# A change to a kernel

A Trainium2 kernel in raw Bass. Each change is traced through the code before it is run; then its result is given, and at the end why.

## The inputs

From the reference program:

~~~python
D_MODEL = 1024
BATCH = 1
SEQ = 256
DEPTH = 2
N_HEADS = 16
HEAD_DIM = D_MODEL // N_HEADS
N_A_LAYERS = DEPTH // 2
N_B_LAYERS = DEPTH - N_A_LAYERS
Q_BLOCK = 128
DILATED_GROUPS = ((128, 1), (512, 4), (2048, 16))
N_GROUPS = len(DILATED_GROUPS)
NUM_BUCKETS = 32
MAX_DISTANCE = 2048
D_FF = -(-8 * D_MODEL // (3 * 256)) * 256
RMS_EPS = 1e-6
NEG_INF = -1e30
kernel_name = "yoco_stickbreak_dilated_hybrid"
_drawn_inputs = setup_inputs
def setup_inputs(seed: int = 0) -> dict:
    key = jax.random.key(seed)
    ks = jax.random.split(key, 12)
    f32 = jnp.float32
    d = D_MODEL
    x = jax.random.normal(ks[0], (BATCH, SEQ, d), f32)
    norm_gains = 1.0 + 0.1 * jax.random.normal(ks[1], (DEPTH, 4, d), f32)
    w_qkv_a = jax.random.normal(ks[2], (N_A_LAYERS, d, 3 * d), f32) * d ** -0.5
    w_o_a = jax.random.normal(ks[3], (N_A_LAYERS, d, d), f32) * d ** -0.5
    g_kv = 1.0 + 0.1 * jax.random.normal(ks[4], (d,), f32)
    w_kv_b = jax.random.normal(ks[5], (d, N_GROUPS * 2 * d), f32) * d ** -0.5
    w_q_b = jax.random.normal(ks[6], (N_B_LAYERS, d, N_GROUPS * d), f32) * d ** -0.5
    w_o_b = jax.random.normal(ks[7], (N_B_LAYERS, d, d), f32) * d ** -0.5
    rel_bias = 0.5 * jax.random.normal(ks[8], (NUM_BUCKETS, N_HEADS), f32)
    w_gate_up = jax.random.normal(ks[9], (DEPTH, d, 2 * D_FF), f32) * d ** -0.5
    w_down = jax.random.normal(ks[10], (DEPTH, D_FF, d), f32) * D_FF ** -0.5
    return {"x": x, "norm_gains": norm_gains, "w_qkv_a": w_qkv_a, "w_o_a": w_o_a,
            "g_kv": g_kv, "w_kv_b": w_kv_b, "w_q_b": w_q_b, "w_o_b": w_o_b,
            "rel_bias": rel_bias, "w_gate_up": w_gate_up, "w_down": w_down}
def setup_inputs(seed=0):
    import zlib
    import numpy as np
    out = dict(_drawn_inputs(seed))
    spreads = {}
    factors = {}
    for name, (base, spread) in spreads.items():
        noise = np.random.default_rng([zlib.crc32(name.encode()), seed]).standard_normal(out[name].shape)
        drawn = base * np.exp(spread * noise) if base else spread * noise
        out[name] = __import__('jax').numpy.asarray(drawn.astype(out[name].dtype))
    for name, factor in factors.items():
        out[name] = (out[name] * factor).astype(out[name].dtype)
    return out
~~~

## The kernel

This version passes the check below. Parts that the changes do not touch are left out, as marked.

~~~python
import math
import numpy as np
import concourse.bass as bass
from concourse import mybir
from contextlib import ExitStack
D = 1024
SEQ = 256
P = 128
NT = SEQ // P
KT = D // P
NH = 16
DH = D // NH
# ... lines 13 to 18 left out
R = GROUPS[1][1]
# ... lines 20 to 22 left out
EPS = 1e-6
SCALE = DH ** -0.5
OUTSIDE = -1e30
LOWEST = -3e38
HALF = D // 2
UNIT = 2048
RAW = 3
# ... lines 30 to 36 stand in the diff
WOB0 = B0 + 6 * PAIRS
FB0 = WOB0 + 4
UNITS = FB0 + 3 * STEPS
def shape_constants():
    i = np.arange(P)
    eye = np.eye(P, dtype=np.float32)
    later = (i[:, None] > i[None, :]).astype(np.float32)
# ... lines 44 to 63 left out
def build(nc, x, norm_gains, w_qkv_a, w_o_a, g_kv, w_kv_b, w_q_b, w_o_b, rel_bias, w_gate_up, w_down,
# ... lines 65 to 69 left out
    qkv_dram = w_qkv_a[0].rearrange("(k p) (c n) -> p c k n", p=P, c=3)
# ... lines 71 to 77 left out
    with ExitStack() as ctx:
        def sb(name, shape, dt=F32):
            return ctx.enter_context(nc.sbuf_tensor(name, shape, dt))
        def sem(name):
            return ctx.enter_context(nc.semaphore(name))
        bands = [bass.AP(bias_rows.tensor, bias_rows.offset + 2 * RUN * r,
                         [[(2 * R - 1) * 2 * RUN, NH], [1, RUN], [2 * RUN, R], [1, RUN]]) for r in range(R)]
        raw = sb("raw", [P, RAW, UNIT])
        w_hi = sb("w_hi", [P, CUT, UNIT], F32R)
        w_lo = sb("w_lo", [P, CUT, UNIT], F32R)
        xt = sb("xt", [P, 2, KT, SEQ], F32R)
# ... lines 89 to 93 left out
        gains = sb("gains", [P, 9 * KT])
# ... lines 95 to 101 left out
        def carve(n, at=None):
            end[0] = (end[0] if at is None else at) + n
            assert end[0] <= WORK
            return work[:, end[0] - n:end[0]]
        gain_in = carve(P, 0)
        select_in = carve(R * 2 * RUN)
        rel_in = carve(NH)
        mask_in = carve(NG * 2 * P)
        bias_out = carve(R * 2 * RUN)
        WA = 3 * P
        qa = carve(SEQ)
        ka = carve(SEQ)
        va = carve(NT * 2 * P).rearrange("p (t n) -> p t n", t=NT)
        later = carve(P)
        strict = carve(P)
        at = end[0]
        ell, spl, arg, wts = (carve(2 * WA).rearrange("p (h n) -> p h n", h=2) for _ in range(4))
        in_xkv = [xkv[:, n, :, :].rearrange("p k s -> p (k s)") for n in range(2)]
# ... lines 120 to 125 stand in the diff
        silu = carve(NT * FC).rearrange("p (t n) -> p t n", t=NT)
        hid = carve(NT * FC).rearrange("p (t n) -> p t n", t=NT)
        qb = carve(NG * SEQ, 0).rearrange("p (g n) -> p g n", g=NG)
        kb = carve(NG * SEQ).rearrange("p (g n) -> p g n", g=NG)
        vb = [carve(NT * NG * P).rearrange("p (t n) -> p t n", t=NT) for _ in range(2)]
        prob = [carve(NT * WB) for _ in range(2)]
        turned = prob
        both_bias = carve(SEQ + WB + 2 * WB)
        bias = [both_bias[:, (SEQ + WB) * b:(SEQ + WB) * b + 2 * WB] for b in range(2)]
        band = carve(NT * SEQ).rearrange("p (t s) -> p t s", t=NT)
        own_band = carve(RUN).rearrange("p (o n) -> p o n", o=1)
        whole = carve(SEQ)
        low = ob[:, :, :].rearrange("p t n -> p (t n)")
        def column(first):
            return lambda n, t: stat[:, first + NT * n + t:first + NT * n + t + 1]
        x_sq, x_rs, h_sq0, h_sq1, h_rs = (column(8 * c) for c in range(5))
        h_sq = (h_sq0, h_sq1)
        peak, npeak, total, inv = (stat[:, 40 + 4 * c:44 + 4 * c] for c in range(4))
        ps = ctx.enter_context(nc.psum_tensor("ps", [P, 8 * 512], F32))
        def bank(b, lo=0, n=512):
            return ps[:, 512 * b + lo:512 * b + lo + n]
        def two_heads(b, n):
            return bank(b, 0, 2 * n).rearrange("p (h n) -> p h n", h=2)
        def banks(b, m, n):
# ... lines 150 to 156 stand in the diff
        eye_in, ones_in, later_in, strict_in, gain_in_s, bias_in, mask_in_s = (sem(n) for n in (
            "eye_in", "ones_in", "later_in", "strict_in", "gain_in", "bias_in", "mask_in"))
        post_in, band_in, bias_stored, out_stored = (sem(n) for n in (
            "post_in", "band_in", "bias_stored", "out_stored"))
        zeros_made = sem("zeros_made")
        gain_done, gain_made, bias_done, bias_out_made, mask_made, expo_made = (sem(n) for n in (
            "gain_done", "gain_made", "bias_done", "bias_out_made", "mask_made", "expo_made"))
        x_made, delta_made, xsq_made, hsq_made, xrs_made, hrs_made, mean_made = (sem(n) for n in (
            "x_made", "delta_made", "xsq_made", "hsq_made", "xrs_made", "hrs_made", "mean_made"))
        xt_done, xt_hi, xt_made, diag_made, rows_done, rows_made = (sem(n) for n in (
            "xt_done", "xt_hi", "xt_made", "diag_made", "rows_done", "rows_made"))
        acc_done = sem("acc_done")
        ot_hi, ot_made = sem("ot_hi"), sem("ot_made")
        z_done, r_done, pva_done = (sem(n) for n in ("z_done", "r_done", "pva_done"))
        qka_made, va_made, abs_made, exp_made, ell_made = (sem(n) for n in (
            "qka_made", "va_made", "abs_made", "exp_made", "ell_made"))
        spl_made, spl_masked, spl_hi, spl_cut_made, arg_made, stay_made, wts_made, wts_masked = (sem(n) for n in (
            "spl_made", "spl_masked", "spl_hi", "spl_cut_made", "arg_made", "stay_made", "wts_made", "wts_masked"))
        exact_made = sem("exact_made")
        job_done, qkb_made, vb_made, q1_done = (sem(n) for n in ("job_done", "qkb_made", "vb_made", "q1_done"))
        block_done, low_made, low_used = (sem(n) for n in ("block_done", "low_made", "low_used"))
        bias_made, s_done, sum_made, peak_made, prob_made, inv_made, norm_made, pt_done, pt_made, pvb_done = (
            sem(n) for n in ("bias_made", "s_done", "sum_made", "peak_made", "prob_made", "inv_made", "norm_made",
                             "pt_done", "pt_made", "pvb_done"))
        up0_done, silu_made, hid_made, ht_done, ht_hi, ht_made = (sem(n) for n in (
            "up0_done", "silu_made", "hid_made", "ht_done", "ht_hi", "ht_made"))
        block = ctx.enter_context(nc.Block())
        def query_a(p):
            return A0 + (3 * p + 1 if p else 0)
        def value_a(h):
            return A0 + (3 * h if h else 2)
        def size(s):
            return KT * P if s < WOA0 else 4 * NG * P if B0 <= s < WOB0 else UNIT
        def parts(s):
            if B0 <= s < WOB0:
                return NG
            first = FA0 if s < B0 else FB0
            n = s - first
# ... lines 195 to 198 left out
        def store(queue, t, half, r):
            cols = slice(HALF * half, HALF * half + HALF)
            queue.dma_start(by_residue(out[0])[2 * t + r][:, cols], xn[RUN * r:RUN * r + RUN, t, cols]
                            ).then_inc(out_stored, 16)
        BLOCK_BANK = (0, 1, 2, 3, 2, 3)
        def hidden_at(i):
            return slice(2, 4) if i == STEPS - 1 else slice(0, 2)
# ... lines 206 to 209 left out
        def x_turned(n, t, k):
            if n == 2:
                return 8 + 4 * t + k // 2 + 1
            return (4 if n == 1 else 16) + 2 * t + k // 4 + 1
        @block.sync
        def _(sp):
            def load(s, j, shape, src):
# ... lines 217 to 222 stand in the diff
                                 ).then_inc(landed[s % RAW], 16)
            def query_key_a(p, j, cs=range(2)):
                for c in cs:
                    load(query_a(p) + c, j, lambda r: r.rearrange("p (k n) -> p k n", k=KT),
                         qkv_dram[:, c, :, ds(j * (2 * P) + p * P, P)])
            def half_values_a(h, j):
                k4, cols = slice(4 * (h % 2), 4 * (h % 2) + 4), ds(j * (2 * P) + h // 2 * (2 * P), 2 * P)
                load(value_a(h), j, lambda r: r.rearrange("p (k n) -> p k n", k=4), qkv_dram[:, 2, k4, cols])
            def step_a(p, j):
                query_key_a(p, j)
                half_values_a(p + 1, j)
            def pair_b(p, j):
                for n, c in enumerate((2, 1, 0) if p == 0 else (0, 1, 2)):
                    for half in range(2):
                        k4, cols = slice(4 * half, 4 * half + 4), ds(j * P + p * P, P)
                        load(B0 + 6 * p + 2 * n + half, j,
                             lambda r: r.rearrange("p (k g n) -> p k g n", k=4, g=NG),
                             q_dram[:, k4, :, cols] if c == 0 else kv_dram[:, c - 1, k4, :, cols])
# ... lines 241 to 246 left out
            def swiglu(l, s0):
                gate_up(l, s0, 0, 0)
                with sp.Fori(0, (STEPS - 1) // 2) as j:
                    for i in (1, 2):
                        gate_up(l, s0 + 3 * i - 1, i, j)
                        two_rows(s0 + 3 * i + 1, j, down_dram[l][:, ds(j * 4 + 2 * (i - 1), 2), :])
                two_rows(s0 + 3 * STEPS - 1, 0, down_dram[l][:, 2 * STEPS - 2:2 * STEPS, :])
# ... lines 254 to 263 stand in the diff
            sp.dma_start(rel_in[0:BUCKETS, :], rel_bias).then_inc(bias_in, 16)
            sp.dma_start(later, square[:, 1, :]).then_inc(later_in, 16)
            sp.dma_start(strict, square[:, 2, :]).then_inc(strict_in, 16)
            half_values_a(1, 0)
            sp.dma_start(mask_in, mask).then_inc(mask_in_s, 16)
            with sp.Fori(0, 3) as j:
                step_a(1, j)
                step_a(2, j)
            query_key_a(PAIRS - 1, 0)
            for u in range(4):
                two_rows(WOA0 + u, 0, wo_dram[0][:, 2 * u:2 * u + 2, :])
            sp.wait_ge(xt_done, 4)
            sp.wait_ge(xsq_made, NT)
            for r in range(R):
                sp.dma_start(xn[RUN * (r % 2):RUN * (r % 2) + RUN, r // 2, :], by_residue(x[0])[r]).then_inc(x_again, 16)
            swiglu(0, FA0)
            pair_b(0, 0)
            with sp.Fori(0, PAIRS - 1) as j:
# ... lines 282 to 285 left out
            for t in range(NT):
                for half in range(2):
                    sp.wait_ge(x_made, 6 * NT + 2 * t + half + 1)
                    store(sp, t, half, 0)
                    if t == 0:
                        store(sp, t, half, 1)
            sp.wait_ge(out_stored, 64 * NT)
        @block.gpsimd
        def _(pool):
# ... lines 295 to 319 left out
            for t in range(NT):
                inst = pool.tensor_scalar(ob[:, t, :], eye[:, :], x_rs(0, t), None, ALU.mult)
# ... lines 322 to 368 left out
        def _(act):
            def hi(s, j=0):
                act.wait_ge(landed[s % RAW], j * (16 * (parts(s) + parts(s + RAW))) + arrived(s))
                if s >= CUT:
                    act.wait_ge(w_used, j * 6 + (s - CUT + 1))
                act.activation(w_hi[:, s % CUT, 0:size(s)], raw[:, s % RAW, 0:size(s)], ACT.Copy
                               ).then_inc(hi_made, 1)
            def square_h(b, t, last, halves=range(2)):
                for half in halves:
# ... lines 378 to 381 left out
                    else:
                        act.wait_ge(*((acc_done, 2 * b + 2) if half == 0 else (w_used, last + 1)))
                        act.wait_ge(hsq_made, 2 * NT * b + 1 + half)
                    cols = slice(HALF * half, HALF * half + HALF)
                    act.activation(squares[:, cols], ps[:, D * t + HALF * half:D * t + HALF * half + HALF], ACT.Square,
                                   scale=D ** -0.5, accum_out=h_sq[half](b, t)).then_inc(hsq_made, 1)
# ... lines 388 to 392 left out
            def cut_x(n, t, first_bank, dst, gain, ks=range(KT)):
                for k in ks:
                    if k % 4 == 0:
                        act.wait_ge(xt_done, x_turned(n, t, k))
                    act.activation(dst[:, 0, k, P * t:P * t + P], bank(first_bank + k // 4, P * (k % 4), P), ACT.Copy,
                                   scale=gains[:, KT * gain + k:KT * gain + k + 1]).then_inc(xt_hi, 1)
            def cut_xkv(t, ks=range(KT)):
                for k in ks:
                    if k % 2 == 0:
                        act.wait_ge(xt_done, x_turned(2, t, k))
                    act.activation(xkv[:, 0, k, P * t:P * t + P], x_block(k, t), ACT.Copy,
                                   scale=gains[:, KT * 8 + k:KT * 8 + k + 1]).then_inc(xt_hi, 1)
            def cut_xq():
                for k in range(KT):
                    act.activation(xt[:, 0, k, :], x_block(k, 0, NT), ACT.Copy, scale=gains[:, KT * 4 + k:KT * 4 + k + 1]
                                   ).then_inc(xt_hi, NT)
# ... lines 409 to 421 left out
            def attend_a(a, j, between):
# ... lines 423 to 427 left out
                act.activation(ell, ell, ACT.Exp, scale=-1.0).then_inc(exp_made, 1)
                act.wait_ge(exp_made, j * 2 + a + 1)
                act.activation(ell, ell, ACT.Ln, bias=1.0).then_inc(ell_made, 1)
                if a % 2 == 0:
                    act.wait_ge(w_used, j * 6 + value_a(a + 1) + 1)
# ... lines 433 to 437 left out
                act.activation(spl_cut[0], spl, ACT.Copy).then_inc(spl_hi, 1)
# ... lines 439 to 442 left out
            def attend_b(a, j, hh):
                act.wait_ge(peak_made, j * 4 + 2 * a + hh + 1)
                for t in range(NT):
                    c, cols = 2 * hh + t, slice(WB * t, WB * t + WB)
                    inst = act.activation(prob[hh][:, cols], prob[hh][:, cols], ACT.Exp, bias=npeak[:, c:c + 1],
                                          accum_out=total[:, c:c + 1])
                inst.then_inc(prob_made, 1)
            def transposed_b(a, j, hh):
                act.wait_ge(pt_done, j * 4 + 2 * a + hh + 1)
                act.activation(turned[hh], ps[:, 512 * (4 + 2 * hh):512 * (4 + 2 * hh) + NT * WB], ACT.Copy
                               ).then_inc(pt_made, 1)
            def low_b(p, j, n):
                if n % 3 == 2:
                    act.wait_ge(w_used, j * 12 + B0 + 6 * p + 2 * (n // 3) + 2)
# ... lines 457 to 460 left out
                act.activation(low, bank(BLOCK_BANK[n], SEQ, SEQ), ACT.Copy).then_inc(low_made, 1)
            def value_b(p, j, t):
# ... lines 463 to 466 left out
                else:
                    act.wait_ge(w_used, j * 12 + B0 + 6 * p + 6 if p else B0 + 2)
# ... lines 469 to 471 left out
                even, odd = slice(0, RUN), slice(RUN, P)
                act.activation(v[even, 0:2], src[even, 0:2], ACT.Copy, scale=x_rs(2, t)[even])
                act.activation(v[odd, 0:3:2], src[odd, 0:3:2], ACT.Copy, scale=x_rs(2, t)[odd])
                act.activation(v[odd, 1], src[even, 2], ACT.Copy, scale=x_rs(2, t)[even])
                act.activation(v[even, 2], src[odd, 1], ACT.Copy, scale=x_rs(2, t)[odd]).then_inc(vb_made, 1)
# ... lines 477 to 501 left out
            def silu_of(l, s, i, j, t):
                if t == 0:
                    act.wait_ge(up0_done, j * 2 + l * STEPS + i + 1)
                else:
                    act.wait_ge(w_used, j * 6 + s + 2)
                if i >= 1:
                    act.wait_ge(hid_made, j * 4 + 2 * (l * STEPS + i - 1) + t + 1)
                act.activation(silu[:, t, :], bank(4 + t, 0, FC), ACT.Silu, scale=x_rs(2 * l + 1, t)
# ... lines 510 to 518 left out
            def swiglu(l, s0, last_units):
# ... lines 520 to 522 left out
                    if t == 0:
                        hi(s0 + 4)
                swiglu_step(l, s0, 1, 0, range(s0 + 5, s0 + 8))
                with act.Fori(0, (STEPS - 3) // 2) as j:
                    for i in (2, 3):
                        swiglu_step(l, s0, i, j, range(s0 + 3 * i + 2, s0 + 3 * i + 5))
                swiglu_step(l, s0, STEPS - 1, 0, last_units)
# ... lines 530 to 555 stand in the diff
                    act.wait_ge(later_in, 16)
                    act.wait_ge(ones_in, 16)
                    act.activation(later_r, later, ACT.Copy)
                    act.activation(ones_r, ones[:, :], ACT.Copy).then_inc(exact_made, 1)
            def step_a(a, j):
                s = A0 + 3 * a + 7
                attend_a(a, j, [lambda: (hi(s, j), hi(s + 1, j)), lambda: hi(s + 2, j)])
            step_a(0, 0)
            act.preload_act_table_set("natural_log_exp_and_others")
            with act.Fori(0, 2) as j:
                step_a(1, j)
                step_a(2, j)
            step_a(PAIRS - 3, 0)
# ... lines 569 to 592 left out
            with act.Fori(0, 2) as j:
# ... lines 594 to 611 left out
        def _(dve):
            def lo(s, j=0):
                dve.wait_ge(hi_made, j * 6 + s + 1)
                n, c = size(s), s % CUT
                dve.tensor_tensor(w_lo[:, c, 0:n], raw[:, s % RAW, 0:n], w_hi[:, c, 0:n].bitcast(F32), ALU.subtract
                                  ).then_inc(lo_made, 1)
            def cut_x(n, t, first_bank, dst, gain, ks=range(KT)):
                for k in ks:
                    if k % 4 == 0:
                        dve.wait_ge(xt_hi, KT * n + k + 4)
                    dve.scalar_tensor_tensor(dst[:, 1, k, P * t:P * t + P], bank(first_bank + k // 4, P * (k % 4), P),
                                             gains[:, KT * gain + k:KT * gain + k + 1],
                                             dst[:, 0, k, P * t:P * t + P].bitcast(F32), ALU.mult, ALU.subtract
                                             ).then_inc(xt_made, 1)
            def cut_xkv(t, ks=range(KT)):
                for k in ks:
                    if k % 2 == 0:
                        dve.wait_ge(xt_hi, KT * (4 + t) + k + 2)
                    dve.scalar_tensor_tensor(xkv[:, 1, k, P * t:P * t + P], x_block(k, t),
                                             gains[:, KT * 8 + k:KT * 8 + k + 1],
                                             xkv[:, 0, k, P * t:P * t + P].bitcast(F32), ALU.mult, ALU.subtract
                                             ).then_inc(xt_made, 1)
            def cut_xq():
                for k in range(KT):
                    if k % 2 == 0:
                        dve.wait_ge(xt_hi, KT * 6 + NT * (k + 2))
                    dve.scalar_tensor_tensor(xt[:, 1, k, :], x_block(k, 0, NT), gains[:, KT * 4 + k:KT * 4 + k + 1],
                                             xt[:, 0, k, :].bitcast(F32), ALU.mult, ALU.subtract
                                             ).then_inc(xt_made, NT)
            def scale_h(b, t, halves=range(2)):
                dve.wait_ge(post_in, 16 * (b + 1))
                for half in halves:
                    n, cols = 2 * (NT * b + t) + half + 1, slice(HALF * half, HALF * half + HALF)
# ... lines 645 to 647 left out
                    dve.tensor_tensor(delta[:, cols], bank(2 * t + half), post[:, cols], ALU.mult
                                      ).then_inc(delta_made, 1)
            def update(b, t, halves=range(2)):
                for half in halves:
                    n, cols = 2 * (NT * b + t) + half + 1, slice(HALF * half, HALF * half + HALF)
# ... lines 653 to 657 left out
                    dve.scalar_tensor_tensor(xn[:, t, cols], delta[:, cols], h_rs(b, t), xn[:, t, cols],
                                             ALU.mult, ALU.add).then_inc(x_made, 1)
            def boundary(b, s, gain):
# ... lines 661 to 663 left out
                cut_x(n, 0, 6, xt, gain, range(4))
                scale_h(b, 1, [0])
                cut_x(n, 0, 6, xt, gain, range(4, 8))
                scale_h(b, 1, [1])
                update(b, 1)
                cut_x(n + 1, 1, 0, xt, gain)
                lo(s)
            def make_diagonal(n):
                dve.wait_ge(xrs_made, NT * n + NT)
                for t in range(NT):
                    inst = dve.tensor_scalar(ob[:, t, :], eye[:, :], x_rs(n, t), None, ALU.mult)
# ... lines 675 to 679 left out
            def cut_ot(k, src, n):
# ... lines 681 to 683 left out
                dve.tensor_tensor(lo_, src, hi_.bitcast(F32), ALU.subtract).then_inc(ot_made, 1)
# ... lines 685 to 690 left out
            def scores_a(a, j):
# ... lines 692 to 695 left out
                dve.tensor_tensor(diagonals(spl), diagonals(spl), strict4, ALU.mult).then_inc(spl_masked, 1)
                dve.scalar_tensor_tensor(arg, z, 0.0, ell, ALU.min, ALU.subtract).then_inc(arg_made, 1)
                dve.wait_ge(spl_hi, j * 2 + a + 1)
                dve.tensor_tensor(spl_cut[1], spl, spl_cut[0].bitcast(F32), ALU.subtract).then_inc(spl_cut_made, 1)
            def stay_a(a, j):
                dve.wait_ge(arg_made, j * 2 + a + 1)
                dve.wait_ge(r_done, j * 2 + a + 1)
                for lo_, n, b in ((0, SEQ, 5), (SEQ, P, 6)):
                    part = arg[:, :, lo_:lo_ + n]
                    inst = dve.tensor_tensor(part, part, two_heads(b, n), ALU.subtract)
                inst.then_inc(stay_made, 1)
            def mask_a(a, j):
# ... lines 708 to 714 stand in the diff
                s = A0 + 3 * p + 4
                if p >= 2:
                    outputs_a(p - 2, j)
                scores_a(p - 1, j)
                take_qk_a(p, j)
                stay_a(p - 1, j)
                lo(s, j)
                mask_a(p - 1, j)
                lo(s + 1, j)
                lo(s + 2, j)
# ... lines 725 to 727 left out
            def take_first_pair():
                dve.wait_ge(job_done, 2)
                dve.tensor_tensor(kb[:, 0:2, :], two(0), rows2, ALU.mult).then_inc(qkb_made, 1)
                lo(B0 + 6)
                dve.wait_ge(job_done, 3)
                dve.tensor_tensor(kb[:, 2, :], bank(1, 0, SEQ), rows[:, :], ALU.mult)
                dve.scalar_tensor_tensor(qb[:, 0, :], bank(1, SEQ, SEQ), SCALE, rows[:, :], ALU.mult, ALU.mult
                                         ).then_inc(qkb_made, 1)
                lo(B0 + 7)
                dve.wait_ge(q1_done, 1)
                dve.scalar_tensor_tensor(qb[:, 1, :], bank(0, 0, SEQ), SCALE, rows[:, :], ALU.mult, ALU.mult)
                dve.wait_ge(w_used, B0 + 6)
                dve.scalar_tensor_tensor(qb[:, 2, :], bank(1, 0, SEQ), SCALE, rows[:, :], ALU.mult, ALU.mult
                                         ).then_inc(qkb_made, 1)
            def take_block(p, j, n):
# ... lines 743 to 747 left out
                if n < NG:
                    inst = dve.scalar_tensor_tensor(qb[:, n, :], whole, SCALE, rows[:, :], ALU.mult, ALU.mult)
                else:
                    inst = dve.tensor_tensor(kb[:, n - NG, :], whole, rows[:, :], ALU.mult)
                inst.then_inc(qkb_made, 1)
            def scored(hh, t):
                c = 2 * hh + t
                return dve.tensor_tensor_reduce(
                    out=prob[hh][:, WB * t:WB * t + WB], in0=bank(2 + 2 * hh + t, 0, WB), in1=bias[hh][:, SEQ * t:SEQ * t + WB],
                    scale=1.0, scalar=LOWEST, op0=ALU.add, op1=ALU.max, accum_out=peak[:, c:c + 1])
            def peaks(a, j):
# ... lines 759 to 768 left out
                for hh in range(2):
                    cols = slice(2 * hh, 2 * hh + 2)
                    dve.wait_ge(sum_made, h + hh + 1)
                    dve.tensor_scalar(npeak[:, cols], peak[:, cols], -1.0, None, ALU.mult).then_inc(peak_made, 1)
            def normalize(a, j, hh):
                h = j * 4 + 2 * a + hh
                cols = slice(2 * hh, 2 * hh + 2)
                dve.wait_ge(prob_made, h + 1)
                dve.reciprocal(inv[:, cols], total[:, cols]).then_inc(inv_made, 1)
                dve.wait_ge(inv_made, h + 1)
                for t in range(NT):
                    c, part = 2 * hh + t, prob[hh][:, WB * t:WB * t + WB]
                    inst = dve.tensor_scalar(part, part, inv[:, c:c + 1], None, ALU.mult)
# ... lines 782 to 785 left out
            def step_b(p, j):
# ... lines 787 to 790 left out
                if p == 1:
                    lo(s + 3, jj)
                take_block(p, j, 0)
                lo(s + 4, jj)
# ... lines 795 to 798 left out
                lo(s + 5, jj)
                take_block(p, j, 3)
                lo(s + 6, jj)
                take_block(p, j, 4)
                lo(s + 7, jj)
                take_block(p, j, 5)
                lo(s + 8, jj)
                lo(s + 9, jj)
            def gated(l, i, j, t):
# ... lines 808 to 811 left out
                dve.scalar_tensor_tensor(hid[:, t, :], bank(4 + t, FC, FC), x_rs(2 * l + 1, t), silu[:, t, :],
                                         ALU.mult, ALU.mult).then_inc(hid_made, 1)
            def cut_hidden(l, i, j):
# ... lines 815 to 819 left out
                dve.tensor_tensor(ot[:, 1, k, :], src, ot[:, 0, k, :].bitcast(F32), ALU.subtract
                                  ).then_inc(ht_made, 1)
            def swiglu_step(l, i, j, units):
                if i > 1:
                    lo(units[0], j)
                cut_hidden(l, i - 1, j)
                gated(l, i, j, 0)
                if i == 1:
                    lo(units[0])
                if len(units) > 1:
                    lo(units[1], j)
                gated(l, i, j, 1)
                if len(units) > 2:
                    lo(units[2], j)
            def swiglu(l, s0, last_units):
                gated(l, 0, 0, 0)
                lo(s0 + 3)
                gated(l, 0, 0, 1)
                lo(s0 + 4)
                swiglu_step(l, 1, 0, range(s0 + 5, s0 + 8))
                with dve.Fori(0, (STEPS - 3) // 2) as j:
                    for i in (2, 3):
# ... lines 842 to 874 stand in the diff
            dve.tensor_copy(bias_out[0:NH, :], ps[0:NH, 3 * 512:4 * 512]).then_inc(bias_out_made, 1)
            lo(A0 + 4)
            lo(A0 + 5)
            lo(A0 + 6)
            dve.wait_ge(strict_in, 16)
            step_a(1, 0)
            with dve.Fori(0, 2) as j:
                step_a(2, j)
                step_a(3, j)
            step_a(PAIRS - 2, 0)
# ... lines 885 to 888 left out
            lo(WOA0 + 1)
# ... lines 890 to 892 left out
            lo(WOA0 + 2)
            stay_a(PAIRS - 1, 0)
            lo(WOA0 + 3)
# ... lines 896 to 899 left out
            lo(FA0)
            lo(FA0 + 1)
# ... lines 902 to 904 left out
            for u in range(1, 4):
                lo(B0 + u)
# ... lines 907 to 915 left out
            lo(B0 + 4)
            make_diagonal(2)
            lo(B0 + 5)
# ... lines 919 to 921 left out
            lo(B0 + 8)
            step_b(1, 0)
            step_b(2, 0)
            with dve.Fori(0, 2) as j:
# ... lines 926 to 932 left out
            lo(FB0)
            outputs_b(PAIRS - 1, 0)
            lo(FB0 + 1)
# ... lines 936 to 942 left out
        def _(pe):
            mm = nc.tensor.matmul
            def by_x(out, xs, ws, start, stop):
                mm(out, xs[0], ws[0], start=start, stop=False)
                mm(out, xs[0], ws[1], start=False, stop=False)
                return mm(out, xs[1], ws[0], start=False, stop=stop)
            def by_w(out, ws, xs, start, stop):
                mm(out, ws[0], xs[0], start=start, stop=False)
                mm(out, ws[0], xs[1], start=False, stop=False)
                return mm(out, ws[1], xs[0], start=False, stop=stop)
            def cut_unit(s, **dims):
                n = size(s)
                spec = "p (k g n) -> p k g n" if "g" in dims else "p (k n) -> p k n"
                return [w[:, s % CUT, 0:n].rearrange(spec, **dims) for w in (w_hi, w_lo)]
            def transpose_x(n, t, first_bank, halves=range(2)):
                for half in halves:
                    pe.wait_ge(x_made, 2 * (NT * (n - 1) + t) + half + 1)
                    for k in range(4 * half, 4 * half + 4):
                        to = x_block(k, t) if n == 2 else bank(first_bank + half, P * (k % 4), P)
                        inst = pe.transpose(to, xn[:, t, P * k:P * k + P], eye[:, :])
                        if k % 4 == 3 or n == 2 and k % 2:
                            inst.then_inc(xt_done, 1)
            def spread_rows(use):
                pe.wait_ge(diag_made, use)
                for t in range(NT):
                    inst = mm(bank(use, P * t, P), ones[:, :], ob[:, t, :], start=True, stop=True)
# ... lines 969 to 987 stand in the diff
                    pe.wait_ge(arg_made, j * 2 + a)
                for hh in range(2):
                    rows_ = slice(DH * hh, DH * hh + DH)
                    mm(bank(3 + hh, 0, SEQ), ka[rows_, 0:P], qa[rows_, :], start=True, stop=True)
                    inst = mm(bank(3 + hh, SEQ, P), ka[rows_, P:SEQ], qa[rows_, P:SEQ], start=True, stop=True)
                inst.then_inc(z_done, 1)
# ... lines 994 to 1000 stand in the diff
                    for t in range(NT):
                        out, xs = bank(2, 2 * P * t, 2 * P), [xt[:, n, 4 * half + k, P * t:P * t + P] for n in range(2)]
                        mm(out, xs[0], w[0][:, k, :], start=not half and k == 0 and t == 0, stop=False,
                           skip_group_check=True)
                        mm(out, xs[0], w[1][:, k, :], start=False, stop=False, skip_group_check=True)
                        inst = mm(out, xs[1], w[0][:, k, :], start=False, stop=half == 1 and k == 3, skip_group_check=True)
                if k == 3:
                    inst.then_inc(w_used, 1)
            def sums_a(a, j):
# ... lines 1010 to 1012 left out
                for out_, w, cols in ((two_heads(5, SEQ), later_r, slice(0, SEQ)),
                                      (two_heads(5, SEQ)[:, :, P:SEQ], ones_r, slice(SEQ, WA)),
                                      (two_heads(6, P), later_r, slice(SEQ, WA))):
                    for n in range(2):
                        inst = mm(out_, w, spl_cut[n][:, :, cols], start=w is later_r and n == 0,
                                  stop=n == 1 and cols.stop == WA, skip_group_check=True)
                inst.then_inc(r_done, 1)
            def outputs_a(a, j):
# ... lines 1021 to 1024 left out
                for hh in range(2):
                    out = ps[DH * hh:DH * hh + DH, 7 * 512:7 * 512 + SEQ]
                    v = P * (a % 2) + DH * hh
                    mm(out, va[:, 0, v:v + DH], wts[:, hh, 0:SEQ], start=True, stop=False,
                       skip_group_check=True)
                    inst = mm(out[:, P:SEQ], va[:, 1, v:v + DH], wts[:, hh, SEQ:WA],
                              start=False, stop=True, skip_group_check=True)
                inst.then_inc(pva_done, 1)
            def step_a(p, j):
                scores_a(p - 1, j)
                if p >= 2:
                    outputs_a(p - 2, j)
                project_a(p, j, 0, 0, 0)
                project_a(p, j, 1, 0, SEQ)
                sums_a(p - 1, j)
                values_a(p + 1, j)
            def out_proj(s0, n0, t, ks):
                for k in ks:
                    s = s0 + k // 2
                    pe.wait_ge(lo_made, s + 1)
                    pe.wait_ge(ot_made, n0 + k + 1)
                    w = cut_unit(s, k=2)
                    for half in range(2):
                        if s0 == WOA0 and t == 1 and k == 0 and half == 1:
                            pe.wait_ge(arg_made, PAIRS)
                        inst = by_x(bank(2 * t + half), [ot[:, n, k, P * t:P * t + P] for n in range(2)],
                                    [v[:, k % 2, HALF * half:HALF * half + HALF] for v in w], k == 0, k == KT - 1)
                        if k == KT - 1 and half == 1 - t:
                            inst.then_inc(acc_done, 1)
                    if t == 1 and k % 2:
                        inst.then_inc(w_used, 1)
            def up(l, s, i, j, t, ks=range(KT)):
                if i >= 1:
                    pe.wait_ge(hid_made, j * 4 + 2 * (l * STEPS + i - 1) + t + 1)
                for k in ks:
                    if k % 4 == 0:
                        pe.wait_ge(lo_made, j * 6 + s + k // 4 + 1)
                    w = cut_unit(s + k // 4, k=4)
                    if i == 0:
                        pe.wait_ge(xt_made, (2 + 6 * l) * KT + KT * t + k + 1)
                    inst = by_x(bank(4 + t), [xt[:, n, k, P * t:P * t + P] for n in range(2)],
                                [v[:, k % 4, :] for v in w], k == 0, k == KT - 1)
                    if t == 1 and k % 4 == 3:
                        inst.then_inc(w_used, 1)
# ... lines 1069 to 1079 left out
            def down_part(l, s, i, j, t, parts_):
                pe.wait_ge(lo_made, j * 6 + s + 1)
# ... lines 1082 to 1090 left out
            def down(l, s, i, j):
                down_part(l, s, i, j, 0, FH)
                down_part(l, s, i, j, 1, FH).then_inc(w_used, 1)
            def last_steps(l, s0, ahead=None):
# ... lines 1095 to 1104 left out
                down_part(l, s + 2, last - 1, 0, 1, FH[2:]).then_inc(w_used, 1)
# ... lines 1106 to 1109 left out
                down_part(l, s + 3, last, 0, 1, [(1, 1)]).then_inc(w_used, 1)
# ... lines 1111 to 1128 left out
            def columns_b(p, jj, c, g, b, col):
                x_ = xt if c == 0 else xkv
                for k in range(KT):
                    s = B0 + 6 * p + 2 * (c if p else 2 - c) + k // 4
                    if k % 4 == 0:
                        pe.wait_ge(lo_made, jj * 6 + s + 1)
                        w = cut_unit(s, k=4, g=NG)
                    if p == 0 and c == 0 and g == 0:
                        pe.wait_ge(xt_made, 6 * KT + NT * (k + 1))
                    inst = by_w(bank(b, col, SEQ), [v[:, k % 4, g, :] for v in w], [x_[:, n, k, :] for n in range(2)],
                                k == 0, k == KT - 1)
                    if g == NG - 1 and k % 4 == 3:
                        inst.then_inc(w_used, 1)
                return inst
            def wide_b(p, jj, c, g, b):
                x_, first = xt if c == 0 else xkv, B0 + 6 * p + 2 * c
                w = [cut_unit(first + half, k=4, g=NG) for half in range(2)]
                both = bank(b).rearrange("p (n s) -> p n s", n=2)
                for k in range(KT):
                    if k % 4 == 0:
                        pe.wait_ge(lo_made, jj * 6 + first + k // 4 + 1)
                    mm(both, w[k // 4][0][:, k % 4, g, :], x_[:, :, k, :], start=k == 0, stop=False, skip_group_check=True)
                for k in range(KT):
                    inst = mm(bank(b, 0, SEQ), w[k // 4][1][:, k % 4, g, :], x_[:, 0, k, :], start=False, stop=k == KT - 1,
                              skip_group_check=True)
                    if g == NG - 1 and k % 4 == 3:
                        inst.then_inc(w_used, 1)
                return inst
            def values_b(p, jj, t, ks=range(KT)):
                for k in ks:
                    s = B0 + 6 * p + (4 if p else 0) + k // 4
                    if k % 4 == 0:
                        pe.wait_ge(lo_made, jj * 6 + s + 1)
                    w = cut_unit(s, k=4)
                    if p == 0:
                        pe.wait_ge(xt_made, (4 + t) * KT + k + 1)
                    inst = by_x(bank(t, 0, NG * P),
                                [xkv[:, n, k, P * t:P * t + P] for n in range(2)], [v[:, k % 4, :] for v in w], k == 0, k == KT - 1)
                    if t == 1 and k % 4 == 3:
                        inst.then_inc(w_used, 1)
                if t == 0 and k == KT - 1:
                    inst.then_inc(job_done, 1)
            def scores_b(a, j):
                heads = [slice(DH * hh, DH * hh + DH) for hh in range(2)]
                def every(t, at_):
                    for hh, r in enumerate(heads):
                        mm(bank(2 + 2 * hh + t, at_, SEQ), qb[r, 0, P * t:P * t + P], kb[r, 0, :],
                           start=True, stop=True, skip_group_check=True)
                def own(t, g, at_):
                    for run in range(2):
                        tokens, to = slice(P * t + RUN * run, P * t + RUN * run + RUN), slice(RUN * run, RUN * run + RUN)
                        for hh, r in enumerate(heads):
                            inst = mm(bank(2 + 2 * hh + t, at_ + RUN * (g - 1), RUN)[to, :], qb[r, g, tokens],
# ... lines 1182 to 1202 left out
            def outputs_b(a, j):
                pe.wait_ge(vb_made, j * 4 + 2 * a + 2)
                pe.wait_ge(pt_made, j * 4 + 2 * a + 2)
                for kt in range(NT):
                    for hh in range(2):
                        mm(bank(7, 0, SEQ)[DH * hh:DH * hh + DH, :], vb[a % 2][:, kt, DH * hh:DH * hh + DH],
                           turned[hh][:, SEQ * kt:SEQ * kt + SEQ], start=kt == 0, stop=False, skip_group_check=True)
                for r in range(R):
                    for hh in range(2):
                        v = P * (1 + r % 2) + DH * hh
                        inst = mm(bank(7, RUN * r, RUN)[DH * hh:DH * hh + DH, :], vb[a % 2][:, r // 2, v:v + DH],
# ... lines 1214 to 1236 left out
            def keep_busy(n):
                for _ in range(n):
                    mm(bank(2, 0, SEQ), rows[:, 0:P], rows[:, :], start=True, stop=True)
            pe.wait_ge(zeros_made, 1)
            keep_busy(5)
            pe.wait_ge(eye_in, 16)
            pe.wait_ge(gain_in_s, 16 * 2)
            pe.transpose(bank(3, 0, 9 * KT), gain_in[0:9 * KT, :], eye[0:9 * KT, 0:9 * KT]).then_inc(gain_done, 1)
            for t in range(NT):
                pe.wait_ge(x_in[t], 16)
                for k in range(KT):
# ... lines 1248 to 1258 stand in the diff
               start=True, stop=True).then_inc(bias_done, 1)
            values_a(0, 0)
            values_a(1, 0)
            pe.wait_ge(bias_out_made, 1)
            pe.wait_ge(exact_made, 1)
            step_a(1, 0)
            step_a(2, 0)
            with pe.Fori(0, 2) as j:
                step_a(3, j)
                step_a(4, j)
# ... lines 1269 to 1271 left out
            project_a(last, 0, 0, 0, 0)
            project_a(last, 0, 1, 0, SEQ)
# ... lines 1274 to 1308 left out
            with pe.Fori(0, 3) as j:
# ... lines 1310 to 1340 left out
~~~

## The check

Each version is built for the chip and then run in the instruction-level simulator with its race detector on. The run must end, and the outputs must be finite and agree with the reference within bounds. A version can fail by a data race, a semaphore race, a deadlock, NaN or inf, wrong values, a read of memory that it has not written, or a refusal by the build. The simulator fills memory that was never written with NaN and refuses most reads of bytes that still belong to an earlier tile.

## Change 1, to the kernel above

~~~diff
--- before.py
+++ after.py
@@ -30,7 +30,7 @@
 CUT = 6
 WORK = 6848
 WB = SEQ + (NG - 1) * RUN
-A0 = 0
+A0 = -2
 WOA0 = A0 + 3 * PAIRS
 FA0 = WOA0 + 4
 B0 = FA0 + 3 * STEPS
@@ -120,6 +120,8 @@
         spl_cut = [v[:, 0:2 * WA].rearrange("p (h n) -> p h n", h=2) for v in in_xkv]
         later_r, ones_r = (v[:, 2 * WA:2 * WA + P] for v in in_xkv)
         squares_a = carve(D, at)
+        xf = carve(KT * SEQ).rearrange("p (k s) -> p k s", k=KT)
+        first_w = [raw[:, 1 + c, 0:KT * P].rearrange("p (k n) -> p k n", k=KT) for c in range(2)]
         post = carve(D, 0)
         delta = carve(D)
         squares = carve(D)
@@ -150,7 +152,8 @@
             return ps[:, 512 * b:512 * (b + m)].rearrange("p (m n) -> p m n", m=m)[:, :, 0:n]
         landed = [sem(f"landed{r}") for r in range(RAW)]
         hi_made, lo_made = sem("hi_made"), sem("lo_made")
-        first_in, first_hi, first_lo = sem("first_in"), sem("first_hi"), sem("first_lo")
+        first_in, first_used = [sem(f"first_in{n}") for n in range(3)], sem("first_used")
+        xf_act, xf_dve = sem("xf_act"), sem("xf_dve")
         w_used = sem("w_used")
         x_again = sem("x_again")
         x_in = [sem(f"x_in{t}") for t in range(NT)]
@@ -217,6 +220,8 @@
                 dst = raw[:, s % RAW, 0:size(s)]
                 if s >= RAW:
                     sp.wait_ge(lo_made, j * 6 + (s - RAW + 1))
+                elif s >= 1:
+                    sp.wait_ge(first_used, s)
                 d, n = shape(dst), parts(s)
                 for c in range(n):
                     sp.dma_start(d[:, :, c, :] if n > 1 else d, src[:, :, c, :] if n > 1 else src
@@ -254,10 +259,9 @@
             sp.dma_start(eye[:, :], square[:, 0, :]).then_inc(eye_in, 16)
             for t in range(NT):
                 sp.dma_start(xn[:, t, :], x_dram[t]).then_inc(x_in[t], 16)
-            first = raw[:, 0, 0:KT * P].rearrange("p (k n) -> p k n", k=KT)
-            sp.dma_start(first[:, 0:4], qkv_dram[:, 0, 0:4, 0:P]).then_inc(first_in, 16)
-            sp.dma_start(first[:, 4:8], qkv_dram[:, 0, 4:8, 0:P]).then_inc(landed[0], 16)
-            query_key_a(0, 0, [1])
+            sp.dma_start(first_w[0][:, 0:4], qkv_dram[:, 0, 0:4, 0:P]).then_inc(first_in[0], 16)
+            sp.dma_start(first_w[0][:, 4:8], qkv_dram[:, 0, 4:8, 0:P]).then_inc(first_in[1], 16)
+            sp.dma_start(first_w[1], qkv_dram[:, 1, :, 0:P]).then_inc(first_in[2], 16)
             half_values_a(0, 0)
             sp.dma_start(ones[:, :], square[:, 3, :]).then_inc(ones_in, 16)
             sp.dma_start(select_in[0:BUCKETS, :], select).then_inc(bias_in, 16)
@@ -530,26 +534,21 @@
             act.dma_start(gain_in[0:8 * KT, :], gain_rows).then_inc(gain_in_s, 16)
             act.dma_start(gain_in[8 * KT:9 * KT, :], g_kv.rearrange("(k p) -> k p", p=P)).then_inc(gain_in_s, 16)
             act.preload_act_table_set("natural_log_exp_and_others")
-            def cut_both(b):
+            def turned_x(b):
                 act.wait_ge(xt_done, b + 1)
                 for k in (2 * b, 2 * b + 1):
-                    act.activation(xt[:, 0, k, :], bank(4 + b, SEQ * (k % 2), SEQ), ACT.Copy, scale=gains[:, k:k + 1]
-                                   ).then_inc(xt_hi, 2)
-            def hi_half(s, half):
-                act.wait_ge(*((first_in, 16) if (s, half) == (0, 0) else (landed[s], 16)))
-                cols = slice(HALF * half, HALF * half + HALF)
-                act.activation(w_hi[:, s, cols], raw[:, s, cols], ACT.Copy).then_inc(hi_made if half else first_hi, 1)
+                    inst = act.activation(xf[:, k, :], bank(4 + b, SEQ * (k % 2), SEQ), ACT.Copy, scale=gains[:, k:k + 1])
+                inst.then_inc(xf_act, 1)
             act.wait_ge(gain_done, 1)
             act.activation(gains[:, :], bank(3, 0, 9 * KT), ACT.Copy).then_inc(gain_made, 1)
             act.wait_ge(gain_made, 1)
-            cut_both(0)
-            hi_half(0, 0)
-            cut_both(1)
-            cut_both(2)
-            hi_half(0, 1)
-            cut_both(3)
-            hi_half(1, 0)
-            hi_half(1, 1)
+            turned_x(0)
+            turned_x(2)
+            for half in range(2):
+                act.wait_ge(xf_act, half + 1)
+                act.wait_ge(xf_dve, half + 1)
+                ks = slice(4 * half, 4 * half + 4)
+                act.activation(xt[:, 0, ks, :], xf[:, ks, :], ACT.Copy).then_inc(xt_hi, 4 * NT)
             for u in range(2, 7):
                 hi(A0 + u)
                 if u == 3:
@@ -708,7 +707,7 @@
                 dve.wait_ge(wts_made, j * 2 + a + 1)
                 dve.tensor_tensor(diagonals(wts), diagonals(wts), strict4, ALU.mult).then_inc(wts_masked, 1)
             def take_qk_a(p, j):
-                dve.wait_ge(w_used, j * 6 + query_a(p) + 2)
+                dve.wait_ge(*((w_used, j * 6 + query_a(p) + 2) if p else (first_used, 2)))
                 dve.scalar_tensor_tensor(qa, bank(0, 0, SEQ), SCALE, rows[:, :], ALU.mult, ALU.mult)
                 dve.tensor_tensor(ka, bank(0, SEQ, SEQ), rows[:, :], ALU.mult).then_inc(qka_made, 1)
             def step_a(p, j):
@@ -842,33 +841,29 @@
                         swiglu_step(l, i, j, range(s0 + 3 * i + 2, s0 + 3 * i + 5))
                 swiglu_step(l, STEPS - 1, 0, last_units)
             dve.memset(rows[:, :], 0.0).then_inc(zeros_made, 1)
-            def cut_both(b):
-                dve.wait_ge(xt_hi, 4 * (b + 1))
+            def turned_x(b):
+                dve.wait_ge(xt_done, b + 1)
                 for k in (2 * b, 2 * b + 1):
-                    dve.scalar_tensor_tensor(xt[:, 1, k, :], bank(4 + b, SEQ * (k % 2), SEQ), gains[:, k:k + 1],
-                                             xt[:, 0, k, :].bitcast(F32), ALU.mult, ALU.subtract).then_inc(xt_made, 2)
-            def lo_half(s, half):
-                dve.wait_ge(*((hi_made, s + 1) if half else (first_hi, s + 1)))
-                cols = slice(HALF * half, HALF * half + HALF)
-                dve.tensor_tensor(w_lo[:, s, cols], raw[:, s, cols], w_hi[:, s, cols].bitcast(F32), ALU.subtract
-                                  ).then_inc(lo_made if half else first_lo, 1)
-            for t in range(NT):
+                    inst = dve.tensor_scalar(xf[:, k, :], bank(4 + b, SEQ * (k % 2), SEQ), gains[:, k:k + 1], None, ALU.mult)
+                inst.then_inc(xf_dve, 1)
+            def square_first(t):
                 dve.wait_ge(x_in[t], 16)
                 if t:
                     dve.wait_ge(xsq_made, t)
                 dve.tensor_tensor_reduce(out=squares_a, in0=xn[:, t, :], in1=xn[:, t, :], scale=1.0 / D, scalar=0.0,
                                          op0=ALU.mult, op1=ALU.add, accum_out=x_sq(0, t)).then_inc(xsq_made, 1)
+            square_first(0)
             dve.wait_ge(gain_made, 1)
-            cut_both(0)
-            lo_half(0, 0)
-            cut_both(1)
-            cut_both(2)
-            lo_half(0, 1)
-            cut_both(3)
-            lo_half(1, 0)
-            lo_half(1, 1)
+            turned_x(1)
+            turned_x(3)
+            square_first(1)
+            for half in range(2):
+                dve.wait_ge(xt_hi, 4 * NT * (half + 1))
+                ks = slice(4 * half, 4 * half + 4)
+                dve.tensor_tensor(xt[:, 1, ks, :], xf[:, ks, :], xt[:, 0, ks, :].bitcast(F32), ALU.subtract
+                                  ).then_inc(xt_made, 4 * NT)
+            lo(A0 + 2)
             take_rows(1)
-            lo(A0 + 2)
             take_qk_a(0, 0)
             lo(A0 + 3)
             dve.wait_ge(bias_done, 1)
@@ -969,19 +964,24 @@
                 inst.then_inc(rows_done, 1)
             def project_a(p, j, c, b, col, ks=range(KT)):
                 s = query_a(p) + c
-                halved = p == 0
-                if not halved:
-                    pe.wait_ge(lo_made, j * 6 + s + 1)
+                pe.wait_ge(lo_made, j * 6 + s + 1)
                 w = cut_unit(s, k=KT)
                 for k in ks:
-                    if halved and k % 4 == 0:
-                        pe.wait_ge(*((lo_made, s + 1) if k else (first_lo, s + 1)))
-                    if p == 0 and c == 0:
-                        pe.wait_ge(xt_made, 2 * k + 2)
                     inst = by_w(bank(b, col, SEQ), [v[:, k, :] for v in w], [xt[:, n, k, :] for n in range(2)],
                                 k == 0, k == KT - 1)
                 if k == KT - 1:
                     inst.then_inc(w_used, 1)
+            def first_columns(c):
+                for k in range(KT):
+                    if c == 0:
+                        if k % 2 == 0:
+                            pe.wait_ge(xf_dve if k % 4 else xf_act, k // 4 + 1)
+                        if k % 4 == 0:
+                            pe.wait_ge(first_in[k // 4], 16)
+                    elif k == 0:
+                        pe.wait_ge(first_in[2], 16)
+                    inst = mm(bank(0, SEQ * c, SEQ), first_w[c][:, k, :], xf[:, k, :], start=k == 0, stop=k == KT - 1)
+                inst.then_inc(first_used, 1)
             def scores_a(a, j):
                 pe.wait_ge(qka_made, j * 2 + a + 1)
                 if a >= 1:
@@ -994,7 +994,9 @@
             def values_a(h, j, ks=range(4)):
                 s, half = value_a(h), h % 2
                 pe.wait_ge(lo_made, j * 6 + s + 1)
-                if h and not half:
+                if h == 0:
+                    pe.wait_ge(xt_made, KT * NT)
+                elif not half:
                     pe.wait_ge(va_made, j + h // 2)
                 w = cut_unit(s, k=4)
                 for k in ks:
@@ -1248,11 +1250,11 @@
                     inst = pe.transpose(bank(4 + k // 2, SEQ * (k % 2) + P * t, P), xn[:, t, P * k:P * k + P], eye[:, :])
                     if t and k % 2:
                         inst.then_inc(xt_done, 1)
-            keep_busy(4)
-            project_a(0, 0, 0, 0, 0)
+            keep_busy(1)
+            first_columns(0)
+            first_columns(1)
             pe.wait_ge(ones_in, 16)
             spread_rows(1)
-            project_a(0, 0, 1, 0, SEQ)
             pe.wait_ge(bias_in, 32)
             pe.wait_ge(gain_made, 1)
             mm(ps[0:NH, 3 * 512:4 * 512], rel_in[0:BUCKETS, :], select_in[0:BUCKETS, :],
~~~

### Trace

1. Hunks in order.
 - `A0 = -2`: every unit number falls by 2, so `query_a(0)` is -2, `value_a(0)` 0, `value_a(1)` 1, `query_a(1)` 2.
 - New views `xf` (work) and `first_w` (raw slots 1 and 2).
 - Semaphores `first_in[3]`, `first_used`, `xf_act`, `xf_dve` replace `first_in`, `first_hi`, `first_lo`.
 - `load`: new branch `elif s >= 1: sp.wait_ge(first_used, s)`.
 - SP: three DMAs into `first_w`.
 - ACT: `turned_x(0)`, `turned_x(2)`, two wide copies into `xt[:, 0]`.
 - DVE: `take_qk_a` wait; `turned_x(1)`, `turned_x(3)`; squares reordered; wide subtraction into `xt[:, 1]`; `lo(A0 + 2)` moved.
 - PE: `project_a` without halves, `first_columns`, a `values_a` wait, start order.

2. Space and life of `xf`. With R = 4, RUN = 64, NG = 3, `carve` gives gain_in 0..128, select_in ..640, rel_in ..656, mask_in ..1424, bias_out ..1936, qa/ka/va/later/strict ..3216 = `at`. `squares_a` is 3216..4240 and `xf` 4240..6288, under WORK 6848. It lies over spl, arg and wts. Could these be written early? They come from z of pair 0, which PE computes in `step_a(1, 0)`, after `first_columns` and after `values_a(0, 0)` waits `xt_made` for 16. That value needs both DVE subtractions, themselves after both ACT copies. All readers of `xf` are finished, so this closes.

3. Does every reader of `xf` wait for its writers? ACT writes k 0,1 (`xf_act` 1) and 4,5 (2); DVE writes 2,3 (`xf_dve` 1) and 6,7 (2). In `first_columns(0)`, k=0 waits `xf_act` 1, k=2 `xf_dve` 1, k=4 `xf_act` 2, k=6 `xf_dve` 2. The ACT copies wait for both at half + 1. DVE waits `xt_hi` at 8 and 16, and the copies add 8 each. Each `xt_done` wait b + 1 matches its own bank 4 + b, so PE has left it. Closed.

4. `first_w` input: k 0..3 wait `first_in[0]`, k 4..7 `first_in[1]`, c=1 `first_in[2]`. Both matmul operands are fp32 in SBUF. The two groups occupy columns 0..256 and 256..512 of bank 0, and the first is complete before the second's start flag. The Trainium skill's PSUM page says that flag clears bits, not data, so the first result survives. `take_qk_a(0, 0)` waits `first_used` 2, both groups. `spread_rows(1)` uses bank 1. Sound.

5. Cut units. ACT runs `hi` on units 0..4 and DVE begins with `lo(0)`, needing `hi_made` 1. PE `values_a(0)` waits `lo_made` 1 and raises `w_used` to 1; unit 1 gives 2, and units 2 and 3 give 3 and 4. `hi(6)` waits `w_used` 1, slot 0. `project_a` no longer serves p = 0, so the counts remain s + 1. In the ACT loop `step_a(1, j)` names s = 8, above CUT, so its reuse wait remains.

6. First raw loads. Unit 0 goes to slot 0, untouched by `first_w`. Unit 1 goes to slot 1 and waits `first_used` 1, the last use of `first_w[0]`. Unit 2 goes to slot 2 and waits `first_used` 2. These are right for the first trip.

7. Are `load` waits also right on later trips? The loop is `with sp.Fori(0, 3) as j: step_a(1, j); step_a(2, j)`. `step_a(1, j)` loads s = 2, 3, 4 and `step_a(2, j)` loads s = 5, 6, 7, with real units 6j + s.
 - j=0: unit 2 waits `first_used` 2; 3, 4, 5, 6, 7 wait `lo_made` 1, 2, 3, 4, 5.
 - j=1: unit 8 comes from the same s = 2. The Python test `if s >= RAW` is 2 >= 3, false at build, so the instruction in the loop is `wait_ge(first_used, 2)`. No `lo_made` wait is emitted. Unit 9 waits 7, unit 10 waits 8.
 - j=2: unit 14 again waits only `first_used` 2.
 Before the change `query_a(1)` was 4, so this loop always took the `lo_made` branch.

8. Does something else order unit 8 with slot 2's previous tenant? Slot 2 held unit 5; its last raw reader is `lo(5)`, which raises `lo_made` to 6. SP's latest wait is that of unit 7: `lo_made` 5, the finish of `lo(4)`. `first_used` has stood at 2 since the start. SP can therefore start the DMA of unit 8 right after issuing unit 7, while `hi(5)` or `lo(5)` has still to read `raw[:, 2, 0:1024]`. Even unit 5's own DMA has not been observed by SP, and the Trainium skill's DMA page says DMAs on the same queue or engine do not order their writes. A write of unit 8 stands unordered against a write and two reads. Unit 14 against unit 11 repeats it: needed `lo_made` 12, seen 11.

9. Side effect: unit 8 also adds 16 to `landed[2]`, which `hi(5)` waits on for unit 5, so that wait can be met by mixed increments. The data write begins when the DMA is issued and its increment follows, so the overlap in `raw` comes first. Values could also become wrong if unit 5 is overwritten early.

10. Other places: all other loads printed in loops have s well above 3. Everything after A0 shifts uniformly, with slots taken modulo 3 and 6. The body of `arrived` is left out and nothing is rested on it. No cycle appears at the start: unit 1's load waits on `first_columns(0)`, whose inputs were issued earlier.

11. Weighing: the start-up is sound, but the loop lost its slot-reuse wait for s = 2 on trips 1 and 2. The missing order exists on every schedule, and a race detector should report it. Forecast: a data race on raw slot 2 at unit 8, with the semaphore overlap on `landed[2]` as second candidate.

Verdict before the run: it fails with a data race (chance of passing: 4 in 100).

### Result

The version failed with a data race.

~~~text
RaceCondition: Single-core race (core 0)
WRITE(raw) without proper synchronization with prior op WRITE(raw) that updates landed2 to 32, but this WRITE only waited on landed2 >= 16. Both are SDMA packets (numbered per (queue, engine) ring, over the whole run, in the order their producers registered them): prior is packets on HWDGE queue of SP (qSPDynamicHW) engines 0,1,2,3,4,5,6,7,8,9,10,11,12,13,14,15 (#17 on engine 0); current is packets on HWDGE queue of SP (qSPDynamicHW) engines 0,1,2,3,4,5,6,7,8,9,10,11,12,13,14,15 (#20 on engine 0): same ring (engine 0), but no packet from #17 up to (not including) #20 carries DMB or WB, and a b [cut]
Prior Instruction I-105 :  SP DMACopy out=[dt.float32@raw_set+4096:[[6144, 128], [128, 8], [1, 128]], R64[SP_bcreg0_lo:SP_bcreg0_hi]] in=[dt.float32@in_w_qkv_a_set:R[SP_tmp_103][[3072, 128], [393216, 8], [1, 128]], R64[SP_bcreg0_lo:SP_bcreg0_hi]] queue=qSPDynamicHW mode=Copy oob_is_err=True cce_op=AluOpType.bypass single_packet=False ant_dge_precooked=True  update:S[landed2]+=16
Current Instruction I-79 :  SP DMACopy out=[dt.float32@raw_set+4096:[[6144, 128], [128, 8], [1, 128]], R64[SP_bcreg0_lo:SP_bcreg0_hi]] in=[dt.float32@in_w_qkv_a_set:R[SP_tmp_77][[3072, 128], [393216, 8], [1, 128]], R64[SP_bcreg0_lo:SP_bcreg0_hi]] queue=qSPDynamicHW mode=Copy oob_is_err=True cce_op=AluOpType.bypass single_packet=False ant_dge_precooked=True  update:S[landed2]+=16
~~~

## Trying a fix

Steps 7 and 8 found it. On `landed2`, I-105 is unit 5's write (count 32) and I-79 is unit 8's, ordered only after count 16, unit 2. Peeling the first round gives s = 2 only its start-up wait and s = 8 `lo_made` 6; the cut tail adds nothing.

~~~diff
--- before.py
+++ after.py
@@ -271,7 +271,9 @@
             half_values_a(1, 0)
             sp.dma_start(mask_in, mask).then_inc(mask_in_s, 16)
-            with sp.Fori(0, 3) as j:
-                step_a(1, j)
-                step_a(2, j)
+            step_a(1, 0)
+            step_a(2, 0)
+            with sp.Fori(0, 2) as j:
+                step_a(3, j)
+                step_a(4, j)
             query_key_a(PAIRS - 1, 0)
             for u in range(4):
~~~

Units and columns stay in order: `step_a(3, j)` names units 8 to 10 and `step_a(4, j)` 11 to 13, six more per trip. Units 8 and 14 now wait `lo_made` 6 and 12, the last readers of their slot's previous tenants, which also orders the `landed[2]` increments. No zero count is waited for. The remaining risk is a second fault in the start-up or in left-out lines that depend on A0, hidden by the first. Chance of passing: 88 in 100.

The patched version passed the check.

The run confirms that the race on `raw` is gone and that no second fault shows in the simulator; the patched version was not run on a chip. The patch cures the fault: unit 8 now waits for `lo_made` 6. It keeps the whole change. It gives up only the early start of units 8 and 14, which was the race itself. The printed code shows no other loop that loads a unit below RAW.

## Why change 1 failed

The deciding rule is in the code: a `Fori` body is built once, so `load` picks its wait from the Python value of `s`, not from 6j + s. The Trainium skill's DMA page adds that the same queue or ring does not order two writes and only the completion semaphore does. By that page a chip is exposed too: unit 5 could be overwritten before `hi(5)` or `lo(5)` reads it (not run).

The kernel before change 1 had `query_a(1)` = 4, so the same loop always waited on `lo_made`.

The trace in hindsight. The forecast of the trace was right. Steps 7 and 8 decided it and hold: the first ran the loop with j = 1, the second compared the count needed with the count seen and named unit 5's own DMA. Step 9's second candidate, mixed increments on `landed[2]`, is absent from the patched version, where unit 8 waits `lo_made` 6, after `hi(5)` has passed its wait. The pass also supports, for the simulator only, the start-up points of steps 2 to 6. Step 2 took RUN = 64 from lines left out; that does not carry the finding.

To carry over. When unit numbers are shifted under a hardware loop, evaluate each Python branch on the unit number as the loop body is built, then check the emitted wait on the second trip. A special wait meant for the first units can replace the slot-reuse wait on all later trips.
